# A change to a kernel

A Trainium2 kernel in Tile. Each change is traced through the code before it is run; then its result is given, and at the end why.

## The inputs

From the reference program:

~~~python
D_MODEL = 2048
BATCH = 1
SEQ = 256
DEPTH = 2
N_MIXERS = 2
N_CONV_LAYERS = (DEPTH + 1) // 2
N_DN_LAYERS = DEPTH // 2
CONV_KERNEL = 31
DN_HEAD_K = 128
DN_HEAD_V = 128
DN_NUM_K_HEADS = D_MODEL // DN_HEAD_K
DN_NUM_V_HEADS = 2 * DN_NUM_K_HEADS
DN_KEY_DIM = DN_NUM_K_HEADS * DN_HEAD_K
DN_VALUE_DIM = DN_NUM_V_HEADS * DN_HEAD_V
DN_QKV_DIM = 2 * DN_KEY_DIM + DN_VALUE_DIM
DN_IN_DIM = DN_QKV_DIM + DN_VALUE_DIM + 4 * DN_NUM_V_HEADS
DN_SHORT_CONV = 5
CHUNK = 64
FFN_HIDDEN = ((8 * D_MODEL // 3 + 255) // 256) * 256
RMS_EPS = 1e-6
LN_EPS = 1e-5
kernel_name = "hybrid_conformer_gdn_encoder"
~~~

The reference program's inputs, by name, type and shape:

~~~text
x: float32 [1, 256, 2048]
mix_norm: float32 [2, 2048]
ffn_norm: float32 [2, 2048]
final_norm: float32 [2048]
cv_w_pw1: float32 [1, 2048, 4096]
cv_b_pw1: float32 [1, 4096]
cv_w_dw: float32 [1, 31, 2048]
cv_b_dw: float32 [1, 2048]
cv_ln_g: float32 [1, 2048]
cv_ln_b: float32 [1, 2048]
cv_w_pw2: float32 [1, 2048, 2048]
cv_b_pw2: float32 [1, 2048]
dn_w_in: float32 [1, 2048, 12416]
dn_w_conv: float32 [1, 5, 8192]
dn_a_log: float32 [1, 2, 32]
dn_dt_bias: float32 [1, 2, 32]
dn_norm_w: float32 [1, 128]
dn_w_out: float32 [1, 4096, 2048]
ffn_w_gate_up: float32 [2, 2048, 11264]
ffn_w_down: float32 [2, 5632, 2048]
~~~

## The kernel

This version passes the check below. Parts that the changes do not touch are left out, as marked.

~~~python
from contextlib import ExitStack
import concourse.bass as bass
import concourse.tile as tile
from concourse import mybir
from concourse._compat import with_exitstack
F32 = mybir.dt.float32
F32R = mybir.dt.float32r
AF = mybir.ActivationFunctionType
ALU = mybir.AluOpType
AX = mybir.AxisListType
P = 128
S = 256
D = 2048
KD = D // P
FFN = 5632
KF = FFN // P
NKH = 16
NVH = 32
TAPS = 31
CK = 8
CS = 4
NEG = -1.0e30
PSB = {"lin": 3, "sum": 1, "a": 1, "b": 2, "g": 1}
HP = 550
OUT0 = 17
LAST = 2500
GATES = [4, 4, 2, 2, 2, 4, 3, 3, 4, 4]
FIRST = 4
SHIFTED = 6
NPE = [5] * 12 + [6, 6, 6, 9]
NPOOL = [11] * 12 + [11, 11, 11, 5]
NDIAG = 16
WP = 800
RAW = 3
HI = 4
XB = 6
PAR = {}
# ... lines 38 to 45 left out
NPAR = _n
CST = {}
NRES = PAR["wdw"]
_n = 0
for _name, _w in (
    ("ident", P), ("ones", P), ("le", P), ("ge", P), ("lt", P), ("gt", P), ("maskf", P), ("maskb", P),
    ("sel", 16), ("bmask", 4), ("fm", 1), ("bm", 1), ("sgn", 1), ("mhalf", 1),
    ("eps6", 1), ("eps5", 1),
):
    CST[_name] = _n
    _n += _w
NCST = _n
def fv(ap, off, *dims):
    return bass.AP(ap.tensor, ap.offset + off, [list(ap.ap[0]), *[list(d) for d in dims]])
class Trunk:
    def __init__(self, ctx, tc, x, par, cst, pw1, pw2, win, wout, gu, dn, out):
# ... lines 62 to 65 left out
        pool = lambda name, **kw: ctx.enter_context(tc.tile_pool(name=name, bufs=1, **kw))
# ... lines 67 to 70 left out
        self.ps = pool("psum", space=bass.MemoryType.PSUM)
        self.uid = 0
        self.pending = None
        self.ahead = self.more = None
        self.turn = False
        self.cst = self.cp.tile([P, NCST], F32, name="cst_sb")
        self.par = self.cp.tile([P, NRES], F32, name="par_sb")
        self.dram = pool("scratch", space=bass.MemoryType.DRAM)
        self.h_d = self.dram.tile([P, KD, S], F32, name="h_d")
    def new_h(self):
        self.hs = ExitStack()
        hp = self.hs.enter_context(self.tc.tile_pool(name=self.nm("resid"), bufs=1))
        self.h = [hp.tile([P, S], F32, tag=f"h{k}", name=self.nm(f"h{k}")) for k in range(KD)]
    def load_h(self, src, a=0, b=KD):
        for k in range(a, b):
            self.nc.sync.dma_start(self.h[k], src[:, k, :])
    def load_first(self, srcs):
        nc = self.nc
        raws = [self.raw_tile() for _ in range(2 * len(srcs))]
        part = lambda c, a, b: [
            nc.sync.dma_start(raws[c // CK * len(srcs) + i][:, (a + c % CK) * P : (b + c % CK) * P],
                              s[:, (c + a) * P : (c + b) * P]) for i, s in enumerate(srcs)]
        self.load_h(self.x, 0, 1)
        nc.scalar.dma_start(self.par, self.par_d[:, :NRES])
# ... lines 95 to 102 left out
    def free_h(self):
        self.hs.close()
    def nm(self, base):
        self.uid += 1
        return f"{base}_{self.uid}"
    def c(self, name, i=0, n=None):
        w = n if n is not None else 1
        return self.cst[:, CST[name] + i : CST[name] + i + w]
    def mat(self, name):
        return self.cst[:, CST[name] : CST[name] + P]
    def p(self, name, i=0):
        return self.par[:, PAR[name] + i : PAR[name] + i + 1]
    def raw_tile(self):
        self.turn = not self.turn
        pool = self.more if self.more is not None and self.turn else self.wp
        return pool.tile([P, CK * P], F32, tag="raw", bufs=RAW, name=self.nm("raw"))
    def raw_weights(self, src, k0, n):
        raw = self.raw_tile()
        self.nc.sync.dma_start(raw[:, : n * P], src[:, k0 * P : (k0 + n) * P])
        return raw
    def halves(self, raw, i, n, pool=None):
        nc = self.nc
        r = raw[:, i * P : (i + n) * P]
        hi, lo = ((pool or self.wp).tile([P, CS * P], F32R, tag=t, bufs=XB if pool else HI, name=self.nm(t))[:, : n * P]
                  for t in ("hi", "lo"))
        with self.tc.high_priority(WP):
            nc.scalar.copy(hi, r)
            nc.vector.tensor_tensor(lo, r, hi.bitcast(F32), op=ALU.subtract)
        return [(hi[:, x * P : (x + 1) * P], lo[:, x * P : (x + 1) * P]) for x in range(n)]
    def products(self, srcs, kt, acts, wide=False, tags=("lin",), pool=None, order=None):
        nc = self.nc
        order = order or range(kt)
        accs = [self.ps.tile([P, 512], F32, tag=t, bufs=PSB[t], name=self.nm("acc")) for t in tags]
        for k0 in range(0, kt, CK):
            n = min(CK, kt - k0)
            raws = self.ahead.pop(0) if self.ahead else [self.raw_weights(s, k0, n) for s in srcs]
            for i in range(0, n, CS):
                m = min(CS, n - i)
                ws = [self.halves(r, i, m, pool) for r in raws]
                for x in range(k0 + i, k0 + i + m):
                    k = order[x]
                    a = acts[k]
                    first, last = x == 0, x == kt - 1
                    for acc, w in zip(accs, ws):
                        hi, lo = w[k - k0 - i]
                        if wide:
                            if not first:
                                nc.tensor.matmul(acc[:, S:], lo, a[:, :S], start=False, stop=False)
                            nc.tensor.matmul(acc, hi, a, start=first, stop=last)
                            if first:
                                nc.tensor.matmul(acc[:, S:], lo, a[:, :S], start=False, stop=False)
                        else:
                            nc.tensor.matmul(acc[:, :S], hi, a[:, :S], start=first, stop=False)
                            nc.tensor.matmul(acc[:, :S], hi, a[:, S:], start=False, stop=False)
                            nc.tensor.matmul(acc[:, :S], lo, a[:, :S], start=False, stop=last)
        if self.pending is not None:
            with self.tc.high_priority(HP):
                self.rstd = self.pending()
            self.pending = None
        return [(acc[:, :S], acc[:, S:]) if wide else acc[:, :S] for acc in accs]
    def linear(self, src, kt, acts, wide=False):
        return self.products([src], kt, acts, wide)[0]
    def split(self, dst, src, eng=None):
        nc = self.nc
        nc.scalar.copy(dst[:, :S], src)
        (eng or nc.vector).tensor_tensor(dst[:, S:], src, dst[:, :S].bitcast(F32), op=ALU.subtract)
    def norm_begin(self):
        self.ss = self.sp.tile([P, S], F32, tag="ss", bufs=2, name=self.nm("ss"))
        self.ss_n = 0
        self.xs = [None] * KD
    def norm_tile(self, k, wname, wi, prep=True, first=None):
        nc = self.nc
        h = self.h[k]
        w = self.p(wname, wi + k)
        if prep:
            xs = self.xp.tile([P, 2 * S], F32R, tag=f"xs{k}", name=self.nm(f"xs{k}"))
            nc.scalar.activation(xs[:, :S], h, AF.Copy, scale=w)
            nc.vector.scalar_tensor_tensor(
                xs[:, S:], h, w, xs[:, :S].bitcast(F32), op0=ALU.mult, op1=ALU.subtract)
            self.xs[k] = xs
        sq = self.ss
        if self.ss_n:
            sq = (first or self.sp).tile([P, S], F32, tag="m" if first else "sq", bufs=4 if first else 1, name=self.nm("sq"))
        last = not prep and k == KD - 1
        if first:
            nc.scalar.activation(sq, h, AF.Square)
        else:
            (nc.vector if last else nc.gpsimd).tensor_tensor(sq, h, h, op=ALU.mult)
        self.rest = sq if last else None
        if last:
            self.warm(AF.Sqrt, self.ss)
        elif self.ss_n:
            (nc.vector if first else nc.gpsimd).tensor_tensor(self.ss, self.ss, sq, op=ALU.add)
        self.ss_n += 1
    def token_sum(self, *ts):
        acc = self.ps.tile([P, S], F32, tag="sum", bufs=PSB["sum"], name=self.nm("tsum"))
        for n, t in enumerate(ts):
            self.nc.tensor.matmul(acc, self.mat("ones"), t, start=(n == 0), stop=(n == len(ts) - 1))
        return acc
    def warm(self, func, after):
        t = self.sp.tile([P, 1], F32, tag="warm", bufs=1, name=self.nm("warm"))
        self.nc.scalar.activation(t, after[:, :1], func)
    def rsqrt(self, src, scale, eps, then=None, out=None):
        nc = self.nc
        r = self.sp.tile([P, S], F32, tag="rstd", bufs=2, name=self.nm("rstd"))
        nc.scalar.activation(r, src, AF.Sqrt, scale=scale, bias=eps)
        if then is not None:
            self.warm(then, r)
        out = r if out is None else out
        nc.vector.reciprocal(out, r)
        return out
    def norm_end(self):
        ss = [self.ss] if self.rest is None else [self.ss, self.rest]
        self.pending = lambda: self.rsqrt(self.token_sum(*ss), 1.0 / D, self.c("eps6"))
    def conv_module(self, next_norm):
# ... lines 218 to 220 left out
        with tc.tile_pool(name="conv", bufs=1, reuse_waits="tile") as cv:
# ... lines 222 to 227 left out
            new = lambda tag, bufs: cv.tile([P, S], F32, tag=tag, bufs=bufs, name=self.nm(tag))
            half = TAPS // 2
            wdw = cv.tile([P, KD * TAPS], F32, name="wdw")
            nc.sync.dma_start(wdw, self.par_d[:, NRES:])
            ups = []
            for i in range(4):
                up = cv.tile([P, S + 2 * half], F32, name=f"up{i}")
# ... lines 235 to 240 left out
            def add(key, t, n, last):
                if n == 0:
                    tag = "a" if key == "s1" else "sum"
                    sums[key] = self.ps.tile([P, S], F32, tag=tag, bufs=PSB[tag], name=self.nm(key))
                nc.tensor.matmul(sums[key], self.mat("ones"), t, start=(n == 0), stop=last)
            def second(j):
                d = us[j]
                if j < SHIFTED:
                    nc.gpsimd.tensor_tensor(d, d, shift, op=ALU.subtract)
                if j >= FIRST:
                    add("s1", d, j - FIRST, j == KD - 1)
                sq = new("lsq", 2)
                self.sq_done = nc.scalar.activation(sq, d, AF.Square)
                add("s2", sq, j, j == KD - 1)
                ds.append(d)
            for j in range(KD):
# ... lines 257 to 267 left out
                with tc.high_priority(LAST if j == KD - 1 else 0):
# ... lines 269 to 276 left out
                    if j == KD - 1:
                        own = self.ps.tile([P, S], F32, tag="b", bufs=PSB["b"], name=self.nm("own"))
                    diags = []
                    for t in range(2, 2 + npe):
                        g = cv.tile([P, P], F32, tag="diag", bufs=NDIAG, name=self.nm("diag"))
                        nc.scalar.activation(g, self.mat("ident"), AF.Copy, scale=w(t))
                        diags.append(g)
                    r = [self.ps.tile([P, S], F32, tag=g, bufs=PSB[g], name=self.nm("r")) for g in ("b", "g")]
# ... lines 285 to 323 left out
            known = nc.vector.scalar_tensor_tensor(var, sums["s2"], 1.0 / D, dq, op0=ALU.mult, op1=ALU.subtract)
            lr, ml = (self.ps.tile([P, S], F32, tag="b", bufs=PSB["b"], name=self.nm("ln")) for _ in range(2))
            self.rsqrt(var, 1.0, self.c("eps5"), AF.Silu, lr)
            order = range(KD)
            ys = [cv.tile([P, 2 * S], F32R, tag=f"y{j}", name=self.nm("y")) for j in order]
# ... lines 329 to 352 left out
    def ffn(self, layer, next_norm, prep=True, store=False):
        nc, tc, sp = self.nc, self.tc, self.sp
        xs = self.xs
        with tc.tile_pool(name=f"ffn{layer}", bufs=1, reuse_waits="tile") as fp:
            hid = []
            for j in range(KF):
                self.more = fp if j > 1 else None
                new = lambda tag: fp.tile([P, S], F32, tag=tag, bufs=2, name=self.nm(tag))
# ... lines 361 to 372 left out
                hs = fp.tile([P, 2 * S], F32R, tag=f"hs{j}", name=self.nm("hs"))
                self.split(hs, hf)
                hid.append(hs)
            self.norm_begin()
            for j in range(KD):
                for acc in self.linear(self.dn[layer, j], KF, hid, wide=True):
                    nc.vector.tensor_tensor(self.h[j], acc, self.h[j], op=ALU.add)
                if store:
                    nc.sync.dma_start(self.h_d[:, j, :], self.h[j])
                self.norm_tile(j, *next_norm, prep=prep)
            self.more = None
            self.norm_end()
    def deltanet(self, next_norm):
# ... lines 386 to 388 left out
        self.c_d = dram.tile([NVH, 2 * S], F32, name="c_d")
        self.rn_d = [dram.tile([4, S], F32, name=f"rn_d{g}") for g in range(NKH // 2)]
        self.a_d = [dram.tile([P, 1024], F32, name=f"a_d{v}") for v in range(NVH)]
        self.z_d = [dram.tile([P, S], F32, name=f"z_d{v}") for v in range(NVH)]
        self.y_d = [dram.tile([P, S], F32, name=f"y_d{v}") for v in range(NVH)]
        G = NKH // 2
        with (tc.tile_pool(name="dn0", bufs=1, reuse_waits="tile") as d0,
              tc.tile_pool(name="dn1", bufs=1, reuse_waits="tile") as d1):
            self.d0, self.d1 = d0, d1
            self.dn_setup()
            self.dn_gates()
            pb, rt, xd = {}, {}, {}
            gate = 0
            for p in range(G + 2):
                if p < G:
                    qk, rt[p] = self.dn_qk(p)
                if p >= 2:
                    v = [self.dn_v(4 * (p - 2) + i) for i in range(4)]
                    with tc.high_priority(HP):
                        on = self.dn_heads(p - 2, v, rt.pop(p - 2), pb.pop(p - 2))
                if p < G:
                    with tc.high_priority(HP):
                        xd[p] = self.dn_front(p, qk)
                        if p % 2:
                            inv = self.dn_lanes((xd[p - 1], xd[p]))
                            for x in range(2):
                                pb[p - 1 + x] = self.dn_inverse(x, xd.pop(p - 1 + x), *inv)
                for _ in range(GATES[p]):
                    self.dn_gate(gate)
                    gate += 1
                if p >= 2:
                    for i in range(4):
                        self.dn_out(4 * (p - 2) + i, on[i])
        self.new_h()
        self.load_h(self.h_d)
        with (tc.tile_pool(name="out0", bufs=1, reuse_waits="tile") as o0,
              tc.tile_pool(name="out1", bufs=1, reuse_waits="tile") as o1):
            ys = []
            for v in range(NVH):
                y = o0.tile([P, S], F32, tag="y", bufs=4, name=self.nm("y"))
                nc.sync.dma_start(y, self.y_d[v])
                t = (o0 if v < OUT0 else o1).tile([P, 2 * S], F32R, tag=f"ys{v}", name=self.nm("ys"))
                self.split(t, y)
                ys.append(t)
            self.norm_begin()
            first = self.products(self.wout[:2], NVH, ys, wide=True, tags=("lin", "lin"))
            for j in range(KD):
                for acc in first[j] if j < 2 else self.linear(self.wout[j], NVH, ys, wide=True):
                    nc.vector.tensor_tensor(self.h[j], acc, self.h[j], op=ALU.add)
                self.norm_tile(j, *next_norm)
            self.norm_end()
    DN = {
        "t": (S, 2), "u": (S, 2), "th": (S, 2), "s2": (S, 3), "qk": (S, 4), "hq": (S, 1), "rb": (2 * S, 1), "kk": (4 * P, 1), "kq": (4 * P, 1),
        "cb": (2 * S, 2), "e": (768, 2), "am": (1024, 2), "ar": (1024, 2), "zr": (S, 1), "xd": (16 * P, 2),
        "w0": (1024, 1), "w1": (1024, 1), "pd": (1024, 2), "F": (256, 2), "pb": (16 * P, 2), "z32": (8 * P, 1), "z64": (8 * P, 1), "bl": (8 * 64, 1),
        "w1s": (S, 2), "w2s": (S, 2), "rx": (S, 2), "ot": (S, 4), "on": (S, 4), "v": (S, 5),
        "stk": (1024, 1), "tri": (1024, 1), "na": (1, 1), "nwh": (1, 1), "dg": (128, 1), "cr": (64, 1),
        "os": (8, 2), "rn": (P, 1), "rt": (8, 3), "rs": (S, 1),
    }
    EARLY = {"stk", "tri", "z32", "z64", "bl", "xd", "w0", "w1", "pd", "F", "cb", "e", "am", "kk", "kq", "rb", "qk", "rn", "rs"}
    def d(self, tag, rows=P):
        n, bufs = self.DN[tag]
        pool = self.d0 if tag in self.EARLY else self.d1
        return pool.tile([rows, n], F32, tag=tag, bufs=bufs, name=self.nm(tag))
    def pst(self, tag, rows=P):
        n, bufs = S if tag in ("b", "sum") else 4 * P, PSB[tag]
        return self.ps.tile([rows, n], F32, tag=tag, bufs=bufs, name=self.nm("ps" + tag))
    def dn_setup(self):
        nc = self.nc
        self.S, self.T = self.d("stk"), self.d("tri")
        self.z32, self.z64, self.bl, self.pb = self.d("z32"), self.d("z64"), self.d("bl"), [self.d("pb"), self.d("pb")]
        for t in (self.z32, self.z64, self.bl, *self.pb):
            nc.gpsimd.memset(t, 0.0)
        nc.gpsimd.memset(self.S, 0.0)
        nc.gpsimd.memset(self.T, 0.0)
        nc.gpsimd.memset(fv(self.T, 0, (33, 32)), 1.0)
        self.na, self.nwh = self.d("na"), self.d("nwh")
        nc.scalar.activation(self.na, self.p("alog"), AF.Exp)
        nc.vector.tensor_scalar(self.na, self.na, -1.0, None, op0=ALU.mult)
        nc.vector.tensor_scalar(self.nwh, self.p("nw"), 0.5, None, op0=ALU.mult)
    def dn_gates(self):
        nc = self.nc
        V = nc.vector
        acc = self.linear(self.win[96], KD, self.xs)
        y, e, r, s, m, q = self.d("t"), self.d("u"), self.d("th"), self.d("s2"), self.d("th"), self.d("s2")
        V.tensor_tensor(y, acc, self.rstd, op=ALU.mult)
        V.tensor_scalar(y, y, self.c("sgn"), self.p("dtb"), op0=ALU.mult, op1=ALU.add)
        V.scalar_tensor_tensor(e, y, -1.0, y, op0=ALU.mult, op1=ALU.max)
        nc.scalar.activation(e, e, AF.Exp, scale=-1.0)
        V.tensor_scalar(m, y, 0.0, None, op0=ALU.max)
        V.tensor_scalar(r, e, 2.0, None, op0=ALU.add)
        V.reciprocal(r, r)
        V.tensor_tensor(s, e, r, op=ALU.mult)
        V.tensor_tensor(q, s, s, op=ALU.mult)
        V.tensor_scalar(r, q, 1.0 / 15, None, op0=ALU.mult)
        for d in (13, 11, 9, 7, 5, 3):
            V.scalar_tensor_tensor(r, r, 1.0 / d, q, op0=ALU.add, op1=ALU.mult)
        V.scalar_tensor_tensor(r, r, 1.0, s, op0=ALU.add, op1=ALU.mult)
        V.scalar_tensor_tensor(m, r, 2.0, m, op0=ALU.mult, op1=ALU.add)
        V.tensor_scalar(m, m, self.na, None, op0=ALU.mult)
        tp = self.pst("b")
        for b in range(2):
            nc.tensor.transpose(tp[:, b * P : (b + 1) * P], m[:, b * P : (b + 1) * P], self.mat("ident"))
        gt = self.d("v")
        nc.scalar.copy(gt, tp)
        gt = gt.rearrange("p (b r) -> p b r", b=2)
        mats = (self.mat("le"), self.mat("ge"))
        ct = self.pst("b")
        for d in range(2):
            c0 = 64 + 32 * d
            for b in range(2):
                nc.tensor.matmul(ct[:, 64 * d + 32 * b : 64 * d + 32 * b + 32], mats[d], gt[:, b, c0 : c0 + 32],
                                 start=True, stop=True)
            nc.tensor.matmul(ct[:, 128 + 32 * d : 160 + 32 * d], self.mat("lt" if d else "gt"),
                             gt[:, d, c0 : c0 + 32], start=True, stop=True)
        self.dg = self.d("dg").rearrange("p (d b v) -> p d b v", d=2, b=2)
        self.cr = self.d("cr").rearrange("p (d v) -> p d v", d=2)
        for d in range(2):
            V.scalar_tensor_tensor(self.dg[:, d], ct[:, 64 * d : 64 * d + 64].rearrange("p (b v) -> p b v", b=2),
                                   -1.0, gt[:, :, 32 * d : 32 * d + 32], op0=ALU.mult, op1=ALU.add)
            V.tensor_tensor(self.cr[:, d], ct[:, 128 + 32 * d : 160 + 32 * d], gt[:, d, 32 * d : 32 * d + 32],
                            op=ALU.add)
        cf = self.pst("a", 32)
        for d in range(2):
            for b in range(2):
                nc.tensor.matmul(cf[:, (2 * d + b) * P : (2 * d + b + 1) * P], gt[:, b, 64 + 32 * d : 96 + 32 * d],
                                 mats[d], start=True, stop=True)
        cs = self.d("cb", 32)
        nc.scalar.copy(cs, cf)
        nc.sync.dma_start(self.c_d, cs)
    def short_conv(self, n):
        nc = self.nc
        acc = self.linear(self.win[n], KD, self.xs)
        t, u = self.d("t"), self.d("u")
        w = lambda i: self.p("wcv", n * 5 + i)
        nc.vector.tensor_tensor(t, acc, self.rstd, op=ALU.mult)
        nc.scalar.activation(u, t, AF.Copy, scale=w(2))
        for i in (0, 1, 3, 4):
            s = i - 2
            lo, hi = max(0, -s), S - max(0, s)
            nc.vector.scalar_tensor_tensor(
                u[:, lo:hi], t[:, lo + s : hi + s], w(i), u[:, lo:hi], op0=ALU.mult, op1=ALU.add)
        return self.silu2(u, "s2" if n >= 2 * NKH else "qk")
    def silu2(self, u, tag):
        nc = self.nc
        th, s2 = self.d("th"), self.d(tag)
        nc.scalar.activation(th, u, AF.Tanh, scale=0.5)
        nc.vector.scalar_tensor_tensor(s2, th, 1.0, u, op0=ALU.add, op1=ALU.mult)
        return s2
    def dn_qk(self, g):
        nc = self.nc
        act = []
        ss = self.pst("sum")
        for r in range(4):
            s2 = self.short_conv((r % 2) * NKH + 2 * g + r // 2)
            sq = self.d("th")
            nc.scalar.activation(sq, s2, AF.Square)
            nc.tensor.matmul(ss[:4], self.c("sel", 4 * r, 4), sq, start=(r == 0), stop=(r == 3))
            act.append(s2)
        rs = self.d("rs", 4)
        nc.scalar.copy(rs, ss[:4])
        tp = self.pst("sum")
        for b in range(2):
            nc.tensor.transpose(tp[:, 4 * b : 4 * b + 4], rs[:, b * P : (b + 1) * P], self.mat("ident")[:4, :4])
        rt = self.d("rt")
        nc.vector.tensor_scalar(rt, tp[:, :8], 4e-6, None, op0=ALU.add)
        nc.gpsimd.tensor_tensor(rt, rt, self.c("mhalf").broadcast_to([P, 8]), op=ALU.pow)
        nc.tensor.transpose(tp[:8, P:], rt, self.mat("ident"))
        rn = self.d("rn", 8)
        nc.scalar.copy(rn, tp[:8, P:])
        for b in range(2):
            nc.sync.dma_start(self.rn_d[g][:, b * P : (b + 1) * P], rn[4 * b : 4 * b + 4])
        rb = self.d("rb")
        keys = self.rn_d[g].rearrange("(h r) s -> r h s", r=2)[1]
        nc.sync.dma_start(rb.rearrange("p (r s) -> p r s", r=2), keys.partition_broadcast(P))
        for r in range(2):
            k = act[2 * r + 1]
            nc.vector.tensor_tensor(k, k, rb[:, r * S : (r + 1) * S], op=ALU.mult)
        return act, rt
    def dn_front(self, g, qk):
        nc = self.nc
        xd = self.d("xd")
        for h in range(2):
            q, k = qk[2 * h], qk[2 * h + 1]
            grams = []
            for x, tag in ((k, "kk"), (q, "kq")):
                ga = self.pst("g")
                for i, (a, b) in enumerate(((0, 1), (0, 0), (1, 1), (1, 0))):
                    nc.tensor.matmul(ga[:, i * P : (i + 1) * P], k[:, a * P : (a + 1) * P], x[:, b * P : (b + 1) * P],
                                     start=True, stop=True)
                gs = self.d(tag)
                nc.scalar.activation(gs, ga, AF.Copy, scale=1.0 if x is k else P ** -0.5)
                grams.append(gs)
            for w in range(2):
                i = 2 * h + w
                v = 4 * g + i
                cbt = self.d("cb")
                nc.sync.dma_start(cbt, self.c_d[v].partition_broadcast(P))
                cb = cbt.rearrange("p (d b i) -> p d b i", d=2, b=2)
                et = self.d("e")
                e = et.rearrange("p (d b i) -> p d b i", d=2, b=3)
                nc.scalar.activation(e[:, 0, 0, :], cb[:, 0, 1, :], AF.Exp, bias=self.cr[:, 0, v : v + 1])
                nc.scalar.activation(e[:, 1, 2, :], cb[:, 1, 0, :], AF.Exp, bias=self.cr[:, 1, v : v + 1])
                for d, mk in ((0, "maskf"), (1, "maskb")):
                    m = self.mat(mk)
                    nc.vector.tensor_tensor(cb[:, d], cb[:, d], fv(m, 0, (0, 2), (1, P)), op=ALU.add)
                    for b in range(2):
                        nc.scalar.activation(e[:, d, b + 1 - d, :], cb[:, d, b, :], AF.Exp,
                                             bias=self.dg[:, d, b, v : v + 1])
                ef = et.rearrange("p (d c) -> p d c", d=2)
                a = self.d("am")
                nc.vector.tensor_tensor(fv(a, 768, (P, 2), (1, P)), fv(grams[0], 0, (384, 2), (1, P)),
                                        fv(et, 0, (640, 2), (1, P)), op=ALU.mult)
                nc.vector.tensor_tensor(fv(xd, i * 2 * P, (8 * P, 2), (1, 2 * P)), fv(grams[0], P, (0, 2), (1, 2 * P)),
                                        fv(et, P, (2 * P, 2), (1, 2 * P)), op=ALU.mult)
                nc.vector.tensor_tensor(fv(a, 0, (384, 2), (1, 384)), fv(grams[1], 0, (P, 2), (1, 384)), ef,
                                        op=ALU.mult)
                nc.sync.dma_start(self.a_d[v], a)
        return xd
    def dn_lanes(self, xds):
        nc = self.nc
        V, S, T = nc.vector, self.S, self.T
        for x, xd in enumerate(xds):
            for q in range(4):
                pr = slice(32 * q, 32 * q + 32)
                for d in range(2):
                    blocks = fv(xd[pr], d * 8 * P + 32 * q, (2 * P, 4), (P, 2), (1, 32))
                    nc.scalar.activation(fv(S[pr], 16 * x + 2 * d, (4, 4), (1, 2), (32, 32)), blocks, AF.Copy, scale=-1.0)
        tr = lambda x: fv(x, 0, (1, 32), (32, 32))
        nt = lambda x: fv(x, 0, (32, 32), (1, 32))
        fm, bm = self.c("fm"), self.c("bm")
        L, tm = self.d("w0"), self.d("w1")
        V.transpose(L, S)
        nc.scalar.activation(nt(tm), tr(L), AF.Copy, scale=bm)
        V.scalar_tensor_tensor(L, L, fm, tm, op0=ALU.mult, op1=ALU.add)
        at = lambda r, c: c * 32 + r
        V.tensor_copy(fv(T, at(0, 1), (66, 16)), fv(L, at(0, 1), (66, 16)))
        F = self.d("F")
        f = lambda j, i, *d: fv(F, 2 * j + i, (4, 8), *d)
        pj = lambda x, r, c, *d: fv(x, at(r, c), (132, 8), *d)
        t0 = fv(F, 64, (2, 8), (1, 2))
        V.tensor_tensor(t0, pj(T, 0, 1, (0, 2)), pj(L, 1, 2, (32, 2)), op=ALU.mult)
        V.tensor_tensor(f(0, 0, (2, 2)), t0, pj(L, 0, 2, (32, 2)), op=ALU.add)
        V.tensor_copy(f(0, 1, (2, 2)), pj(L, 1, 2, (32, 2)))
        V.tensor_copy(pj(T, 0, 2, (1, 2)), f(0, 0, (1, 2)))
        V.tensor_tensor(t0, f(0, 0, (1, 2)), pj(T, 2, 3, (0, 2)), op=ALU.mult)
        V.tensor_tensor(pj(T, 0, 3, (1, 2)), f(1, 0, (1, 2)), t0, op=ALU.add)
        for s in (4, 8, 16):
            for p in range(16 // s):
                b = 2 * s * p
                F = self.d("F")
                for i0 in range(0, s, 4):
                    n = s - i0
                    x = fv(self.d("pd"), 0, (4 * n, s), (n, 4), (1, n))
                    V.tensor_tensor(x, fv(T, at(b + i0, b + i0), (0, s), (1, 4), (32, n)),
                                    fv(L, at(b + i0, b + s), (32, s), (0, 4), (1, n)), op=ALU.mult)
                    V.tensor_reduce(fv(F, i0, (s, s), (1, 4)), x, op=ALU.add, axis=AX.X)
                for j0 in range(0, s, 4):
                    n = j0 + 4
                    x = fv(self.d("pd"), 0, (s * n, 4), (n, s), (1, n))
                    V.tensor_tensor(x, fv(F, 0, (0, 4), (1, s), (s, n)),
                                    fv(T, at(b + s, b + s + j0), (32, 4), (0, s), (1, n)), op=ALU.mult)
                    V.tensor_reduce(fv(T, at(b, b + s + j0), (32, 4), (1, s)), x, op=ALU.add, axis=AX.X)
        tm = self.d("w1")
        nc.scalar.activation(nt(tm), tr(T), AF.Copy, scale=bm)
        V.scalar_tensor_tensor(tm, T, fm, tm, op0=ALU.mult, op1=ALU.add)
        tb, tt = self.d("w0"), self.d("pd")
        V.transpose(tb, tm)
        V.transpose(nt(tt), tr(tm))
        return tt, tb
    def dn_inverse(self, x, xd, tt, tb):
        nc = self.nc
        V, A = nc.vector, nc.scalar
        z32, z64, bl, pb = self.z32, self.z64, self.bl, self.pb[x]
        rows = lambda a, n: slice(32 * a, 32 * (a + n))
        copy = lambda dst, src: A.copy(dst, src)
        blocks = lambda t, r, c, n: fv(t[r], c, (P, 8), (1, n))
        pbv = lambda r, d, c, n, i=0, k=4: fv(pb[r], (4 * i + 2 * d) * P + c, (4 * P, k), (P, 2), (1, n))
        ts = lambda t, r, d: fv(t[r], 16 * x + 2 * d, (4, 4), (1, 2), (32, 32))
        both = lambda t, e: fv(t, 16 * x + 4 * (e // 2) + e % 2, (2, 2), (32, 32))
        for q in range(4):
            r, d, c = rows(q, 1), q % 2, 32 * (q ^ 1)
            A.activation(blocks(z32, r, c, 32), fv(xd[r], d * 8 * P + c, (P, 8), (1, 32)), AF.Copy, scale=-1.0)
        for d in range(2):
            r, c = rows(2 * d, 2), 64 * (1 - d)
            A.activation(blocks(z64, r, c, 64), fv(xd[r], d * 8 * P + c, (P, 8), (1, 64)), AF.Copy, scale=-1.0)
        for q in range(4):
            r = rows(q, 1)
            copy(fv(pb[r], 32 * q, (P, 16), (1, 32)), fv(tb[r], 16 * x, (1, 16), (32, 32)))
            copy(fv(bl[r], 32 * (q % 2), (2 * 64, 4), (64, 2), (1, 32)), ts(tt, r, q // 2))
        def each(lhs, rhs, n, es=range(8)):
            o = self.pst("a")
            for m, e in enumerate(es):
                nc.tensor.matmul(o[:, m * n : (m + 1) * n], lhs[:, e * P : (e + 1) * P], rhs(e), start=True, stop=True)
            return o
        o = each(z32, lambda e: both(tt, e), 64)
        for q in range(4):
            r = rows(q, 1)
            A.copy(blocks(z32, r, 32 * (q ^ 1), 32), fv(o[r], 32 * (1 - q % 2), (64, 8), (1, 32)))
        o = each(z32, lambda e: both(tb, e), 64)
        for q in range(4):
            r, d = rows(q, 1), q % 2
            V.tensor_copy(pbv(r, d, 32 * (q ^ 1), 32), fv(o[r], 32 * d, (128, 4), (64, 2), (1, 32)))
        for d in range(2):
            V.transpose(fv(bl[rows(1 + d, 1)], 32 * d, (64, 8), (1, 32)), fv(o[rows(3 * d, 1)], 32 * d, (64, 8), (1, 32)))
        o = each(z64, lambda e: bl[:, e * 64 : (e + 1) * 64], 64)
        for d in range(2):
            r = rows(2 * d, 2)
            A.copy(blocks(z64, r, 64 * (1 - d), 64), fv(o[r], 0, (64, 8), (1, 64)))
        for h in range(2):
            o = each(z64, lambda e: fv(pb, (4 * (e // 2) + e % 2) * P + 64, (2 * P - 64, 2), (1, 64)), P, range(4 * h, 4 * h + 4))
            for d in range(2):
                r = rows(2 * d, 2)
                V.tensor_copy(pbv(r, d, 64 * (1 - d), 64, 2 * h, 2), fv(o[r], 64 * d, (2 * P, 2), (P, 2), (1, 64)))
        return pb
    def dn_heads(self, g, vs, rt, pb):
        nc = self.nc
        blk = lambda t, m: t[:, m * P : (m + 1) * P]
        ot, os = [], self.d("os")
        for i in range(4):
            v = vs[i]
            inv = lambda m: blk(pb, 4 * i + m)
            ar = self.d("ar")
            nc.sync.dma_start(ar, self.a_d[4 * g + i])
            w1, w2, rx = self.d("w1s"), self.d("w2s"), self.d("rx")
            def two(dst, terms):
                o = self.pst("b")
                for b, (l, r) in enumerate(terms):
                    nc.tensor.matmul(blk(o, b), l, r, start=True, stop=True)
                return o
            nc.scalar.copy(w1, two(w1, ((inv(0), blk(v, 0)), (inv(3), blk(v, 1)))))
            o = two(rx, ((blk(ar, 7), blk(w1, 1)), (blk(ar, 6), blk(w1, 0))))
            nc.vector.tensor_tensor(rx, v, o[:, :S], op=ALU.subtract)
            nc.scalar.copy(w2, two(w2, ((inv(2), blk(rx, 0)), (inv(1), blk(rx, 1)))))
            fa, ba, fb, bb = blk(w1, 0), blk(w2, 0), blk(w2, 1), blk(w1, 1)
            o = self.pst("b")
            for b, terms in ((0, ((1, fa), (3, ba), (5, bb))), (1, ((0, fa), (2, fb), (4, bb)))):
                for n, (l, r) in enumerate(terms):
                    nc.tensor.matmul(blk(o, b), blk(ar, l), r, start=(n == 0), stop=(n == 2))
            t = self.d("ot")
            nc.scalar.copy(t, o[:, :S])
            sq = self.d("hq")
            for b in range(2):
                nc.scalar.activation(blk(sq, b), blk(t, b), AF.Square, accum_out=os[:, 2 * i + b : 2 * i + b + 1])
            ot.append(t)
        osv, rq = fv(os, 0, (4, 2), (2, 2), (1, 2)), fv(rt, 0, (2, 2), (0, 2), (4, 2))
        nc.vector.tensor_tensor(osv, osv, rq, op=ALU.mult)
        nc.vector.tensor_tensor(osv, osv, rq, op=ALU.mult)
        nc.vector.tensor_scalar(os, os, 1.0 / P, self.c("eps6"), op0=ALU.mult, op1=ALU.add)
        nc.gpsimd.tensor_tensor(os, os, self.c("mhalf").broadcast_to([P, 8]), op=ALU.pow)
        nc.vector.tensor_tensor(osv, osv, rq, op=ALU.mult)
        on = []
        for i in range(4):
            tp = self.pst("b")
            for b in range(2):
                s = os[:, 2 * i + b : 2 * i + b + 1]
                nc.scalar.activation(blk(ot[i], b), blk(ot[i], b), AF.Copy, scale=s)
                nc.tensor.transpose(blk(tp, b), blk(ot[i], b), self.mat("ident"))
            t = self.d("on")
            nc.scalar.activation(t, tp, AF.Copy, scale=self.nwh)
            on.append(t)
        return on
    def dn_v(self, n):
        nc = self.nc
        s2 = self.short_conv(2 * NKH + n)
        tp = self.pst("sum")
        for b in range(2):
            nc.tensor.transpose(tp[:, b * P : (b + 1) * P], s2[:, b * P : (b + 1) * P], self.mat("ident"))
        v = self.d("v")
        nc.scalar.activation(v, tp, AF.Copy, scale=0.5)
        return v
    def dn_gate(self, n):
        nc = self.nc
        acc = self.linear(self.win[64 + n], KD, self.xs)
        z = self.d("t")
        nc.vector.tensor_tensor(z, acc, self.rstd, op=ALU.mult)
        nc.sync.dma_start(self.z_d[n], self.silu2(z, "s2"))
    def dn_out(self, n, on):
        nc = self.nc
        z = self.d("zr")
        nc.sync.dma_start(z, self.z_d[n])
        nc.vector.tensor_tensor(z, on, z, op=ALU.mult)
        nc.sync.dma_start(self.y_d[n], z)
    def finish(self):
        nc = self.nc
        for k in range(KD):
            nc.scalar.activation(self.h[k], self.h[k], AF.Copy, scale=self.p("finn", k))
        rstd = self.pending()
        for k in range(KD):
            o = self.h[k]
            (nc.gpsimd if k % 3 == 1 else nc.vector).tensor_tensor(o, o, rstd, op=ALU.mult)
            (nc.sync if k % 2 else nc.scalar).dma_start(self.out[:, k, :], o)
        self.free_h()
@with_exitstack
def trunk_kernel(ctx: ExitStack, tc: tile.TileContext, x, par, cst, pw1, pw2, win, wout, gu, dn, out):
    t = Trunk(ctx, tc, x, par, cst, pw1, pw2, win, wout, gu, dn, out)
    t.conv_module(("ffnn", 0))
    t.ffn(0, ("mixn", KD), store=True)
    t.deltanet(("ffnn", KD))
    t.ffn(1, ("finn", 0), prep=False)
    t.finish()
def constants():
# ... lines 791 to 808 left out
    put("sel", np.tile(np.eye(4, dtype=np.float32).reshape(1, 16), (P, 1)))
# ... lines 810 to 817 left out
    z64 = np.zeros((64,), np.float32)
# ... lines 819 to 827 left out
    blk = lambda w: np.ascontiguousarray(
        w.reshape(w.shape[0] // P, P, w.shape[1] // P, P).transpose(2, 1, 0, 3)).reshape(w.shape[1] // P, P, -1)
# ... lines 830 to 840 left out
def kernel(**inputs):
# ... lines 842 to 846 left out
    args = [
        nc.dram_tensor(f"in_{n}", a.shape, mybir.dt.from_np(a.dtype), kind="ExternalInput").ap()
        for n, a in arrays.items()
    ]
    args.append(nc.dram_tensor("out_0", (P, KD, S), F32, kind="ExternalOutput").ap())
# ... lines 852 to 857 left out
~~~

## The check

Each version is built for the chip and then run in the instruction-level simulator with its race detector on. The run must end, and the outputs must be finite and agree with the reference within bounds. A version can fail by a data race, a semaphore race, a deadlock, NaN or inf, wrong values, a read of memory that it has not written, or a refusal by the build. The simulator fills memory that was never written with NaN and refuses most reads of bytes that still belong to an earlier tile. Tile gives a tile its slot at its first write; tiles of one tag take their slots in the order in which the code first writes them, while other ready work may be reordered; a deadlock over slots is found when the kernel is built.

## Change 1, to the kernel above

~~~diff
--- before.py
+++ after.py
@@ -24,7 +24,11 @@
 HP = 550
 OUT0 = 17
 LAST = 2500
-GATES = [4, 4, 2, 2, 2, 4, 3, 3, 4, 4]
+ORDER = "q0 zzz q1 zzzzzzzz q2 v0 q3 zzz v1 q4 v2 q5 zzz v3 q6 v4 q7 zzz v5 v6 zzzz v7 zzzzzzzz".split()
+LAG = 6
+STEP = 3
+LANES = 44
+CHAIN = 1200
 FIRST = 4
 SHIFTED = 6
 NPE = [5] * 12 + [6, 6, 6, 9]
@@ -71,6 +75,7 @@
         self.ps = pool("psum", space=bass.MemoryType.PSUM)
         self.uid = 0
         self.pending = None
+        self.tasks = None
         self.ahead = self.more = None
         self.turn = False
         self.cst = self.cp.tile([P, NCST], F32, name="cst_sb")
@@ -155,11 +160,25 @@
                             nc.tensor.matmul(acc[:, :S], hi, a[:, :S], start=first, stop=False)
                             nc.tensor.matmul(acc[:, :S], hi, a[:, S:], start=False, stop=False)
                             nc.tensor.matmul(acc[:, :S], lo, a[:, :S], start=False, stop=last)
+                if self.tasks is not None:
+                    self.step()
         if self.pending is not None:
             with self.tc.high_priority(HP):
                 self.rstd = self.pending()
             self.pending = None
         return [(acc[:, :S], acc[:, S:]) if wide else acc[:, :S] for acc in accs]
+    def spawn(self, task):
+        self.tasks.append([self.now, task])
+    def step(self):
+        self.now += 1
+        for t in list(self.tasks):
+            if t[0] <= self.now:
+                with self.tc.high_priority(CHAIN):
+                    n = next(t[1], None)
+                if n is None:
+                    self.tasks.remove(t)
+                else:
+                    t[0] = self.now + n
     def linear(self, src, kt, acts, wide=False):
         return self.products([src], kt, acts, wide)[0]
     def split(self, dst, src, eng=None):
@@ -397,28 +416,25 @@
             self.d0, self.d1 = d0, d1
             self.dn_setup()
             self.dn_gates()
-            pb, rt, xd = {}, {}, {}
-            gate = 0
-            for p in range(G + 2):
-                if p < G:
-                    qk, rt[p] = self.dn_qk(p)
-                if p >= 2:
-                    v = [self.dn_v(4 * (p - 2) + i) for i in range(4)]
-                    with tc.high_priority(HP):
-                        on = self.dn_heads(p - 2, v, rt.pop(p - 2), pb.pop(p - 2))
-                if p < G:
-                    with tc.high_priority(HP):
-                        xd[p] = self.dn_front(p, qk)
-                        if p % 2:
-                            inv = self.dn_lanes((xd[p - 1], xd[p]))
-                            for x in range(2):
-                                pb[p - 1 + x] = self.dn_inverse(x, xd.pop(p - 1 + x), *inv)
-                for _ in range(GATES[p]):
-                    self.dn_gate(gate)
-                    gate += 1
-                if p >= 2:
-                    for i in range(4):
-                        self.dn_out(4 * (p - 2) + i, on[i])
+            with tc.manual_schedule(engines={mybir.EngineType.PE}):
+                self.tasks, self.now = [], 0
+                self.v, self.gated, self.inv, self.rt, self.heads_done = {}, 0, {}, {}, [False] * G
+                xd = {}
+                for what in ORDER:
+                    n = int(what[1:]) if what[0] in "qv" else 0
+                    if what[0] == "q":
+                        self.dn_qk(n, xd)
+                    elif what[0] == "v":
+                        for i in range(4 * n, 4 * n + 4):
+                            self.dn_v(i)
+                        self.spawn(self.dn_heads(n))
+                    else:
+                        for _ in what:
+                            self.dn_gate(self.gated)
+                            self.gated += 1
+                while self.tasks:
+                    self.step()
+                self.tasks = None
         self.new_h()
         self.load_h(self.h_d)
         with (tc.tile_pool(name="out0", bufs=1, reuse_waits="tile") as o0,
@@ -438,14 +454,14 @@
                 self.norm_tile(j, *next_norm)
             self.norm_end()
     DN = {
-        "t": (S, 2), "u": (S, 2), "th": (S, 2), "s2": (S, 3), "qk": (S, 4), "hq": (S, 1), "rb": (2 * S, 1), "kk": (4 * P, 1), "kq": (4 * P, 1),
+        "t": (S, 2), "u": (S, 2), "th": (S, 2), "s2": (S, 3), "qk": (S, 4), "sq": (S, 2), "rb": (2 * S, 1), "kk": (4 * P, 1), "kq": (4 * P, 1),
         "cb": (2 * S, 2), "e": (768, 2), "am": (1024, 2), "ar": (1024, 2), "zr": (S, 1), "xd": (16 * P, 2),
         "w0": (1024, 1), "w1": (1024, 1), "pd": (1024, 2), "F": (256, 2), "pb": (16 * P, 2), "z32": (8 * P, 1), "z64": (8 * P, 1), "bl": (8 * 64, 1),
-        "w1s": (S, 2), "w2s": (S, 2), "rx": (S, 2), "ot": (S, 4), "on": (S, 4), "v": (S, 5),
+        "w1s": (S, 2), "w2s": (S, 2), "rx": (S, 2), "ot": (S, 4), "on": (S, 2), "v": (S, 6),
         "stk": (1024, 1), "tri": (1024, 1), "na": (1, 1), "nwh": (1, 1), "dg": (128, 1), "cr": (64, 1),
-        "os": (8, 2), "rn": (P, 1), "rt": (8, 3), "rs": (S, 1),
+        "os": (8, 2), "rn": (P, 1), "rt": (8, 4), "rs": (S, 1),
     }
-    EARLY = {"stk", "tri", "z32", "z64", "bl", "xd", "w0", "w1", "pd", "F", "cb", "e", "am", "kk", "kq", "rb", "qk", "rn", "rs"}
+    EARLY = {"stk", "tri", "z32", "z64", "bl", "xd", "w0", "w1", "pd", "F", "cb", "e", "am", "kk", "kq", "rb", "qk", "rn", "rs", "sq"}
     def d(self, tag, rows=P):
         n, bufs = self.DN[tag]
         pool = self.d0 if tag in self.EARLY else self.d1
@@ -535,24 +551,36 @@
         nc.scalar.activation(th, u, AF.Tanh, scale=0.5)
         nc.vector.scalar_tensor_tensor(s2, th, 1.0, u, op0=ALU.add, op1=ALU.mult)
         return s2
-    def dn_qk(self, g):
-        nc = self.nc
-        act = []
-        ss = self.pst("sum")
+    def dn_qk(self, g, xd):
+        nc = self.nc
+        act, sqs = [], []
+        self.spawn(self.dn_norm(g, act, sqs, xd))
         for r in range(4):
             s2 = self.short_conv((r % 2) * NKH + 2 * g + r // 2)
-            sq = self.d("th")
+            sq = self.d("sq")
             nc.scalar.activation(sq, s2, AF.Square)
-            nc.tensor.matmul(ss[:4], self.c("sel", 4 * r, 4), sq, start=(r == 0), stop=(r == 3))
             act.append(s2)
+            sqs.append((self.now, sq))
+    def dn_norm(self, g, act, sqs, xd):
+        nc = self.nc
+        ss = None
+        for r in range(4):
+            while len(sqs) <= r or self.now < sqs[r][0] + LAG:
+                yield 1
+            if r == 0:
+                ss = self.pst("sum")
+            nc.tensor.matmul(ss[:4], self.c("sel", 4 * r, 4), sqs[r][1], start=(r == 0), stop=(r == 3))
         rs = self.d("rs", 4)
         nc.scalar.copy(rs, ss[:4])
+        yield STEP
         tp = self.pst("sum")
         for b in range(2):
             nc.tensor.transpose(tp[:, 4 * b : 4 * b + 4], rs[:, b * P : (b + 1) * P], self.mat("ident")[:4, :4])
         rt = self.d("rt")
+        self.rt[g] = rt
         nc.vector.tensor_scalar(rt, tp[:, :8], 4e-6, None, op0=ALU.add)
         nc.gpsimd.tensor_tensor(rt, rt, self.c("mhalf").broadcast_to([P, 8]), op=ALU.pow)
+        yield STEP
         nc.tensor.transpose(tp[:8, P:], rt, self.mat("ident"))
         rn = self.d("rn", 8)
         nc.scalar.copy(rn, tp[:8, P:])
@@ -564,10 +592,18 @@
         for r in range(2):
             k = act[2 * r + 1]
             nc.vector.tensor_tensor(k, k, rb[:, r * S : (r + 1) * S], op=ALU.mult)
-        return act, rt
-    def dn_front(self, g, qk):
-        nc = self.nc
-        xd = self.d("xd")
+        yield LAG
+        yield from self.dn_front(g, act, xd)
+        if g % 2:
+            xds = [xd.pop(g - 1), xd.pop(g)]
+            inv = self.dn_lanes(xds)
+            yield LANES
+            for x in range(2):
+                yield from self.dn_inverse(x, xds[x], *inv)
+                self.inv[g - 1 + x] = self.pb[x]
+    def dn_front(self, g, qk, xds):
+        nc = self.nc
+        xd = xds[g] = self.d("xd")
         for h in range(2):
             q, k = qk[2 * h], qk[2 * h + 1]
             grams = []
@@ -579,6 +615,7 @@
                 gs = self.d(tag)
                 nc.scalar.activation(gs, ga, AF.Copy, scale=1.0 if x is k else P ** -0.5)
                 grams.append(gs)
+                yield 2
             for w in range(2):
                 i = 2 * h + w
                 v = 4 * g + i
@@ -604,7 +641,6 @@
                 nc.vector.tensor_tensor(fv(a, 0, (384, 2), (1, 384)), fv(grams[1], 0, (P, 2), (1, 384)), ef,
                                         op=ALU.mult)
                 nc.sync.dma_start(self.a_d[v], a)
-        return xd
     def dn_lanes(self, xds):
         nc = self.nc
         V, S, T = nc.vector, self.S, self.T
@@ -681,45 +717,55 @@
             for m, e in enumerate(es):
                 nc.tensor.matmul(o[:, m * n : (m + 1) * n], lhs[:, e * P : (e + 1) * P], rhs(e), start=True, stop=True)
             return o
+        yield 0
         o = each(z32, lambda e: both(tt, e), 64)
         for q in range(4):
             r = rows(q, 1)
             A.copy(blocks(z32, r, 32 * (q ^ 1), 32), fv(o[r], 32 * (1 - q % 2), (64, 8), (1, 32)))
+        yield STEP
         o = each(z32, lambda e: both(tb, e), 64)
         for q in range(4):
             r, d = rows(q, 1), q % 2
             V.tensor_copy(pbv(r, d, 32 * (q ^ 1), 32), fv(o[r], 32 * d, (128, 4), (64, 2), (1, 32)))
         for d in range(2):
             V.transpose(fv(bl[rows(1 + d, 1)], 32 * d, (64, 8), (1, 32)), fv(o[rows(3 * d, 1)], 32 * d, (64, 8), (1, 32)))
+        yield STEP + 1
         o = each(z64, lambda e: bl[:, e * 64 : (e + 1) * 64], 64)
         for d in range(2):
             r = rows(2 * d, 2)
             A.copy(blocks(z64, r, 64 * (1 - d), 64), fv(o[r], 0, (64, 8), (1, 64)))
+        yield STEP
         for h in range(2):
             o = each(z64, lambda e: fv(pb, (4 * (e // 2) + e % 2) * P + 64, (2 * P - 64, 2), (1, 64)), P, range(4 * h, 4 * h + 4))
             for d in range(2):
                 r = rows(2 * d, 2)
                 V.tensor_copy(pbv(r, d, 64 * (1 - d), 64, 2 * h, 2), fv(o[r], 64 * d, (2 * P, 2), (P, 2), (1, 64)))
-        return pb
-    def dn_heads(self, g, vs, rt, pb):
+            yield STEP
+    def dn_heads(self, g):
         nc = self.nc
         blk = lambda t, m: t[:, m * P : (m + 1) * P]
-        ot, os = [], self.d("os")
-        for i in range(4):
-            v = vs[i]
+        while g not in self.inv or (g and not self.heads_done[g - 1]) or any(4 * g + i not in self.v for i in range(4)):
+            yield 1
+        pb, rt = self.inv.pop(g), self.rt.pop(g)
+        ot, os = [None] * 4, self.d("os")
+        def two(terms):
+            o = self.pst("b")
+            for b, (l, r) in enumerate(terms):
+                nc.tensor.matmul(blk(o, b), l, r, start=True, stop=True)
+            return o
+        def head(i):
+            v = self.v.pop(4 * g + i)
             inv = lambda m: blk(pb, 4 * i + m)
             ar = self.d("ar")
             nc.sync.dma_start(ar, self.a_d[4 * g + i])
             w1, w2, rx = self.d("w1s"), self.d("w2s"), self.d("rx")
-            def two(dst, terms):
-                o = self.pst("b")
-                for b, (l, r) in enumerate(terms):
-                    nc.tensor.matmul(blk(o, b), l, r, start=True, stop=True)
-                return o
-            nc.scalar.copy(w1, two(w1, ((inv(0), blk(v, 0)), (inv(3), blk(v, 1)))))
-            o = two(rx, ((blk(ar, 7), blk(w1, 1)), (blk(ar, 6), blk(w1, 0))))
+            nc.scalar.copy(w1, two(((inv(0), blk(v, 0)), (inv(3), blk(v, 1)))))
+            yield
+            o = two(((blk(ar, 7), blk(w1, 1)), (blk(ar, 6), blk(w1, 0))))
             nc.vector.tensor_tensor(rx, v, o[:, :S], op=ALU.subtract)
-            nc.scalar.copy(w2, two(w2, ((inv(2), blk(rx, 0)), (inv(1), blk(rx, 1)))))
+            yield
+            nc.scalar.copy(w2, two(((inv(2), blk(rx, 0)), (inv(1), blk(rx, 1)))))
+            yield
             fa, ba, fb, bb = blk(w1, 0), blk(w2, 0), blk(w2, 1), blk(w1, 1)
             o = self.pst("b")
             for b, terms in ((0, ((1, fa), (3, ba), (5, bb))), (1, ((0, fa), (2, fb), (4, bb)))):
@@ -727,48 +773,55 @@
                     nc.tensor.matmul(blk(o, b), blk(ar, l), r, start=(n == 0), stop=(n == 2))
             t = self.d("ot")
             nc.scalar.copy(t, o[:, :S])
-            sq = self.d("hq")
             for b in range(2):
-                nc.scalar.activation(blk(sq, b), blk(t, b), AF.Square, accum_out=os[:, 2 * i + b : 2 * i + b + 1])
-            ot.append(t)
+                nc.scalar.activation(blk(o, b), blk(t, b), AF.Square, accum_out=os[:, 2 * i + b : 2 * i + b + 1])
+            ot[i] = t
+            yield
+        for h in range(2):
+            for _ in zip(head(2 * h), head(2 * h + 1)):
+                yield STEP
+        self.heads_done[g] = True
         osv, rq = fv(os, 0, (4, 2), (2, 2), (1, 2)), fv(rt, 0, (2, 2), (0, 2), (4, 2))
         nc.vector.tensor_tensor(osv, osv, rq, op=ALU.mult)
         nc.vector.tensor_tensor(osv, osv, rq, op=ALU.mult)
         nc.vector.tensor_scalar(os, os, 1.0 / P, self.c("eps6"), op0=ALU.mult, op1=ALU.add)
         nc.gpsimd.tensor_tensor(os, os, self.c("mhalf").broadcast_to([P, 8]), op=ALU.pow)
         nc.vector.tensor_tensor(osv, osv, rq, op=ALU.mult)
-        on = []
         for i in range(4):
+            for b in range(2):
+                nc.scalar.activation(blk(ot[i], b), blk(ot[i], b), AF.Copy, scale=os[:, 2 * i + b : 2 * i + b + 1])
+        yield STEP + 1
+        for i in range(4):
+            while self.gated <= 4 * g + i:
+                yield 1
             tp = self.pst("b")
             for b in range(2):
-                s = os[:, 2 * i + b : 2 * i + b + 1]
-                nc.scalar.activation(blk(ot[i], b), blk(ot[i], b), AF.Copy, scale=s)
                 nc.tensor.transpose(blk(tp, b), blk(ot[i], b), self.mat("ident"))
-            t = self.d("on")
-            nc.scalar.activation(t, tp, AF.Copy, scale=self.nwh)
-            on.append(t)
-        return on
+            on = self.d("on")
+            nc.scalar.activation(on, tp, AF.Copy, scale=self.nwh)
+            z = self.d("zr")
+            nc.sync.dma_start(z, self.z_d[4 * g + i])
+            nc.vector.tensor_tensor(z, on, z, op=ALU.mult)
+            nc.sync.dma_start(self.y_d[4 * g + i], z)
+            yield 1
     def dn_v(self, n):
-        nc = self.nc
-        s2 = self.short_conv(2 * NKH + n)
-        tp = self.pst("sum")
+        self.spawn(self.dn_turn(n, self.short_conv(2 * NKH + n), self.now + LAG))
+    def dn_turn(self, n, s2, at):
+        nc = self.nc
+        while self.now < at:
+            yield 1
+        tp = self.pst("g")
         for b in range(2):
             nc.tensor.transpose(tp[:, b * P : (b + 1) * P], s2[:, b * P : (b + 1) * P], self.mat("ident"))
         v = self.d("v")
-        nc.scalar.activation(v, tp, AF.Copy, scale=0.5)
-        return v
+        nc.scalar.activation(v, tp[:, :S], AF.Copy, scale=0.5)
+        self.v[n] = v
     def dn_gate(self, n):
         nc = self.nc
         acc = self.linear(self.win[64 + n], KD, self.xs)
         z = self.d("t")
         nc.vector.tensor_tensor(z, acc, self.rstd, op=ALU.mult)
         nc.sync.dma_start(self.z_d[n], self.silu2(z, "s2"))
-    def dn_out(self, n, on):
-        nc = self.nc
-        z = self.d("zr")
-        nc.sync.dma_start(z, self.z_d[n])
-        nc.vector.tensor_tensor(z, on, z, op=ALU.mult)
-        nc.sync.dma_start(self.y_d[n], z)
     def finish(self):
         nc = self.nc
         for k in range(KD):
~~~

### Trace

1. The diff, hunk by hunk.
 - Constants: `GATES` goes; `ORDER`, `LAG = 6`, `STEP = 3`, `LANES = 44`, `CHAIN = 1200` come.
 - `__init__`: `self.tasks = None`.
 - `products`: a `self.step()` per group of four k tiles; `spawn` and `step` are added.
 - `deltanet`: the loop becomes task generators inside `tc.manual_schedule(engines={mybir.EngineType.PE})`.
 - `DN`: "hq" goes, "sq" (S, 2) comes, "on" 4 to 2, "v" 5 to 6, "rt" 3 to 4; "sq" goes to pool d0.
 - `dn_qk`/`dn_norm`: sums on PSUM "sum", delayed.
 - `dn_front`, `dn_inverse`, `dn_heads`: yields; the squares are written to PSUM `o` of tag "b".
 - `dn_v`/`dn_turn`: the transposes move from "sum" to "g". `dn_out` is folded into `dn_heads`.

2. The clock. `kt` is 16 and `CS` is 4, so each linear makes 4 steps. A q or v takes 16 steps, a z takes 4. Ends from `ORDER`: q0 16, q1 44, q2 92, v0 108, q3 124, v1 152, q4 168, v2 184, q5 200, v3 228, q6 244, v4 260, q7 276, three gates 288, v5 304, v6 320, four gates 336, v7 352, eight gates 384. `dn_gates` runs before `self.tasks` is set and adds none.

3. Can two `dn_norm` tasks overlap on the single "sum" bank? With q ending at T, the last sum is at T+6, `tp` at T+9 and its last transpose at T+12. A directly following q would open `ss` at T+10, but no two q's are adjacent; the next opens at T+22 at the earliest (three gates between). Closed by `ORDER`.

4. Do the heads read `pb` before the next pair overwrites it? Lanes for g=1 come at 70, so the inverse starts at 114. Its stages fall at 114, 115, 118, 122, 125 and 128, and `self.inv[0]` is set at 131; `inv[1]` at 148. `dn_heads(0)` runs 131 to 155 and `dn_heads(1)` 158 to 182; the next pair starts at 194 and 211. For pair 4/5 the inverses start at 270 and 287, after heads 2 (211 to 235) and 3 (235 to 259). Pair 6/7 starts at 346 and 363, after heads 4 (287 to 311) and 5 (311 to 335). The `pb` contents are the right ones.

5. Can `xd`, two slots, stall? `dn_front(4)` first writes `xd` at 190, while xd(2) is read by inverse copies issued at 194. The PE gram at 192 can be held, through the one "kk" slot. The releasing copies are ScalarE `A.activation(blocks(z32...` and z64 ones; they need xd(2) and earlier readers of z32/z64, and no PE instruction after 192. Only PE is named in the manual schedule, so those copies can go ahead. The 266/270 case for xd(6) is alike. Not a cycle.

6. "ot" has 4 slots. Heads(3) reaches its first "ot" at 244; heads(2)'s transposes are at 239 to 242. Heads(5) reaches it at 320, after 315 to 318; heads(7) at 396, after 391 to 394. The `self.gated` wait: heads(5) needs more than 23 by 342, and 24 are done at 336. The z rows are therefore written before they are read.

7. Are the PSUM squares legal? `nc.scalar.activation(blk(o, b), blk(t, b), AF.Square, accum_out=...)` writes fp32 to PSUM from ScalarE. The Trainium skill's page on PSUM allows ScalarE writes there of 4-byte dtypes. `tp[:, :S]` matches the 256 columns of `v`.

8. Do six "v" slots suffice? A v tile is first written by ScalarE in `dn_turn`, 6 steps after its linear, and released after `nc.vector.tensor_tensor(rx, v, o[:, :S], ...)`, which is in a head's second stage.
 - v1: turns at 146, 150, 154, 158; heads(0) issues rx at 134 and 146. Enough.
 - v3: turns at 222 to 234; heads(2) issues rx at 214 and 226. At 222 two of v2 remain. Enough.
 - v5: 298 to 310; heads(4) issues rx at 290 and 302. Enough.
 - v6: 314 to 326; heads(5) issues rx at 314 and 326. At most six live.
 - v7: linears end at 340, 344, 348, 352; turns at 346, 350, 354, 358.

9. When does heads(6) free v6? `dn_norm(7)`: last sum 282, then 285, 288, front at 294, 296, 298, 300, and lanes at 302. `yield LANES` resumes at 346; the inverse runs 346, 347, 350, 354, 357, 360 and sets `self.inv[6]` at 363. Heads(6), spawned at 320, spins on `g not in self.inv` until 363, and its first rx comes at 366.

10. Slots at v7: v24 to v27 are all held until 366 or later. v28 at 346 is the fifth, v29 at 350 the sixth. v30 at 354 is the seventh and has no slot. Does only ScalarE wait, so that the rest passes? `dn_turn(30)` has already transposed into `tp = self.pst("g")`, and `PSB["g"]` is 1. That bank is released only after `nc.scalar.activation(v, tp[:, :S], ...)`, which has no destination slot.

11. At 358 `dn_turn(31)` asks for "g" and issues two PE transposes. They wait for the bank, hence for the v30 copy, hence for a v slot, hence for rx of heads(6), whose input `o` comes from PE matmuls written at 363 and 366. With PE held to the written order, those matmuls stand behind the transposes of 358. The cycle is PE transpose 31, bank "g", copy v30, slot "v", rx of heads(6), PE matmul at 366. VectorE or ScalarE reordering cannot break it: rx needs those matmuls, and no other "v" tile is free. A free reordering on PE would break it, but `manual_schedule` names PE.

12. Could the count be off? The gate linears between 336 and 384 add steps only as counted, and `dn_gates`' `gt`, also tag "v", has its last reader in `dn_gates`. A slip of one or two steps leaves 358 before 366.

13. Left out: parts of `__init__`, `ffn` and `deltanet`'s opening, not needed for the cycle. No other fault was found: `pb`, "sum", "ot" and the z order close. The forecast is a slot deadlock at v7, found while building, resting on PE keeping its written order.

Verdict before the run: it deadlocks (chance of passing: 14 in 100).

### Result

The version deadlocked.

~~~text
DeadlockException: Deadlock detected!
Tile ar_4858_23407 (needed by I-23408, InstDMACopy from kernel.py::760) is waiting for a slot of tag 'ar' of pool 'dn1' (bufs=2); all of that tag's slots are held by ar_4794_23077, ar_4799_23086.
Tile v_4757_22871 (needed by I-22872, InstActivation from kernel.py::817) is waiting for a slot of tag 'v' of pool 'dn1' (bufs=6); all of that tag's slots are held by v_4548_21827, v_4579_21957, v_4600_22065, v_4628_22172, v_4720_22660, v_4739_22774.
Tile psg_4773_22956 (needed by I-22957, InstMatmult from kernel.py::815) is waiting for a slot of tag 'g' of pool 'psum' (bufs=1); all of that tag's slots are held by psg_4756_22868.
Tile hi_4791_23046 (needed by I-23048, InstTensorCopy from kernel.py::134) is waiting for a slot of tag 'hi' of pool 'weights' (bufs=4); all of that tag's slots are held by hi_4776_22963, hi_4778_22979, hi_4786_23012, hi_4788_23028.
Tile raw_4828_23231 (needed by I-23232, InstDMACopy from kernel.py::126) is waiting for a slot of tag 'raw' of pool 'weights' (bufs=3); all of that tag's slots are held by raw_4790_23044, raw_4811_23132, raw_4818_23174.
If the tiles on a line above must be live at the same time, raise bufs= for their tag or give some of them another tag.
  line 905, in kernel: with tile.TileContext(nc, schedule_with_timeline_sim=True) as tc:
~~~

## Trying a fix

Steps 9 to 11 found it: v_4757_22871 is v30 without a seventh slot, and psg_4773_22956, wanted by `dn_turn(31)`, waits for psg_4756_22868. One cure is to relieve tag 'v' before 358; another is to delay the v7 turns. Placing four gates of `ORDER` before v7 delays its turns without spending SBUF.

~~~diff
--- before.py
+++ after.py
@@ -25,5 +25,5 @@
 OUT0 = 17
 LAST = 2500
-ORDER = "q0 zzz q1 zzzzzzzz q2 v0 q3 zzz v1 q4 v2 q5 zzz v3 q6 v4 q7 zzz v5 v6 zzzz v7 zzzzzzzz".split()
+ORDER = "q0 zzz q1 zzzzzzzz q2 v0 q3 zzz v1 q4 v2 q5 zzz v3 q6 v4 q7 zzz v5 v6 zzzzzzzz v7 zzzz".split()
 LAG = 6
 STEP = 3
~~~

The v7 turns move to 362, 366, 370 and 374. v28 and v29 take slots five and six; heads(6) issues its first two rx at 366, before v30 and v31 need slots. There are still 32 gates, 24 of them by 336 and all by 384, before heads(6) transposes near 391. No space is added. Left-out code and later waits, or numerical and race faults hidden by the failed build, remain the risk. Chance of passing: 80 in 100.

The patched version passed the check.

The run confirms that the reordered `ORDER` builds and passes the check; the patched version was not run on a chip. The patch cures the fault: the v7 turns that need freed slots now follow the rx of heads 6. It gives up v7 ending at 352, now 368, with four more gates ahead of it. The margin still rests on `ORDER`, `LAG` and `LANES`: `dn_turn` takes "g" before securing a "v" slot.

## Why change 1 failed

With PE held to the written order, a slot must not depend for its release on PE work written behind a PE instruction that waits for it. The order rule is read from the code's `manual_schedule` naming PE, and the runs agree with that reading. Before the change, no such schedule held PE, and `dn_heads` was written directly after each group of four `dn_v` calls, with five "v" slots.

On a chip. The build stops while the instructions are being ordered, so no program exists and nothing reaches a chip.

The trace in hindsight. The forecast was right, by the real cause. Steps 8 to 11 decided it, and their clock, inverse, heads and slot numbers recount the same. The message settles the doubt in step 12, and it fits step 5, since no "xd" line appears. Step 11 rested on reading `manual_schedule` as holding PE to the written order. The patched version keeps that schedule and passes once the turns come later, which agrees with the reading but does not test it alone.

To carry over. When a change holds PE to the written order and interleaves tasks by step counts, compute when each slot is asked for and when its release is issued. Follow any shortage back to PE: a slot freed only by PE work written later than a PE instruction that waits behind it is a cycle.
